# A change to a kernel

A Trainium2 kernel in raw Bass for eight cores. Each change is traced through the code before it is run; then its result is given, and at the end why.

## The inputs

From the reference program:

~~~python
D_MODEL = 1024
BATCH = 1
SEQ = 1024
DEPTH = 1
EPS = 1e-6
CONV_DIM = 512
CONV_WIDTH = 31
NSA_HEADS = 8
NSA_KV_HEADS = 2
HEAD_DIM = 64
NSA_GROUP = NSA_HEADS // NSA_KV_HEADS
NSA_Q_DIM = NSA_HEADS * HEAD_DIM
NSA_KV_DIM = NSA_KV_HEADS * HEAD_DIM
CMP_LEN = 32
CMP_STRIDE = 16
CMP_HIDDEN = 128
SEL_BLOCK = 64
SEL_TOPK = 16
WINDOW = 512
Q_BLOCK = 128
FORCE_SCORE = 1e4
LRU_DIM = 512
LRU_HEADS = 8
LRU_BLOCK = LRU_DIM // LRU_HEADS
LRU_CONV_WIDTH = 4
LRU_C = 8.0
FFN_DIM = ((-(-8 * D_MODEL // 3)) + 255) // 256 * 256
IN_SIZES = [2 * CONV_DIM, NSA_Q_DIM, 6 * NSA_KV_DIM, 3 * NSA_HEADS, LRU_DIM, LRU_DIM]
IN_DIM = sum(IN_SIZES)
IN_SPLITS = [int(v) for v in np.cumsum(IN_SIZES)[:-1]]
N_BRANCH = 3
kernel_name = "hybrid_conv_nsa_rglru_adaln"
~~~

The reference program's inputs, by name, type and shape, before any split over the cores:

~~~text
x: float32 [1, 1024, 1024]
c: float32 [1, 1024]
w_mod: float32 [1, 1024, 6144]
b_mod: float32 [1, 6144]
norm_mix: float32 [1, 1024]
norm_ffn: float32 [1, 1024]
w_in: float32 [1, 1024, 3352]
conv_w_dw: float32 [1, 31, 512]
conv_b_dw: float32 [1, 512]
conv_ln_g: float32 [1, 512]
conv_ln_b: float32 [1, 512]
conv_w_out: float32 [1, 512, 1024]
nsa_pe_k: float32 [1, 32, 64]
nsa_w_ck1: float32 [1, 2048, 128]
nsa_w_ck2: float32 [1, 128, 64]
nsa_pe_v: float32 [1, 32, 64]
nsa_w_cv1: float32 [1, 2048, 128]
nsa_w_cv2: float32 [1, 128, 64]
nsa_w_out: float32 [1, 512, 1024]
lru_w_conv: float32 [1, 4, 512]
lru_b_conv: float32 [1, 512]
lru_w_a: float32 [1, 8, 64, 64]
lru_b_a: float32 [1, 512]
lru_w_x: float32 [1, 8, 64, 64]
lru_b_x: float32 [1, 512]
lru_lam: float32 [1, 512]
lru_w_out: float32 [1, 512, 1024]
w_merge: float32 [1, 1024, 3072]
b_merge: float32 [1, 3072]
w_out: float32 [1, 1024, 1024]
w_ffn_in: float32 [1, 1024, 5632]
w_ffn_out: float32 [1, 2816, 1024]
final_norm: float32 [1024]
~~~

## The kernel

This version passes the check below. Parts that the changes do not touch are left out, as marked.

~~~python
from contextlib import ExitStack
import numpy as np
import concourse.bass as bass
from concourse import mybir
F32 = mybir.dt.float32
F32R = mybir.dt.float32r
ALU = mybir.AluOpType
ACT = mybir.ActivationFunctionType
NCORES = 8
P = 128
S = 1024
D = 1024
KT = D // P
NB = S // P
OWN = S - P
HW = 512
EPS = 1e-6
CONV = 512
CC = CONV // P
TAPS = 31
HALO = TAPS - 1
NCV = P + HALO
LTAPS = 4
HD = 64
HEADS = 8
GROUP = 4
CMP_LEN, CMP_STRIDE = 32, 16
NL = CMP_LEN // 2
NCMP = (S - CMP_LEN) // CMP_STRIDE + 1
WIN = 512
KW = WIN + P
# ... lines 32 to 35 left out
SLOPES = [2.0 ** (-8.0 * (h + 1) / HEADS) for h in range(HEADS)]
KB = 1024
C_Q = 2 * CONV
C_KV = C_Q + HEADS * HD
C_GATE = C_KV + 6 * P
C_LX = C_GATE + 3 * HEADS
# ... lines 42 to 46 left out
for _name, _len in (("valid", NB), ("keep", NB), ("b_sc0", KT), ("b_sh0", KT), ("norm_mix", KT), ("b_sc2", KT),
                    ("b_sh2", KT), ("b_g1", KT), ("b_g2", KT), ("norm_ffn", KT), ("conv_b", CC), ("ln_g", CC), ("ln_b", CC), ("lru_b", CC),
                    ("lru_ba", CC), ("lru_bx", CC), ("lam", CC), ("conv_w", CC * TAPS), ("lru_w", CC * LTAPS),
                    ("pe_k", NL), ("pe_v", NL)):
    COL[_name] = (_n, _len)
    _n += _len
NCOL = _n
# ... lines 54 to 61 stand in the diff
UNITS += [f"wo{h}{k}" for h in range(2) for k in QK]
for _i in range(NF + 2):
    if _i < NF:
        UNITS += [f"fi{_i}{k}" for k in QK]
# ... lines 66 to 76 stand in the diff
    for u in units:
        if u == AT["fi00"]:
            more = list(range(n, n + extra))
            ring = more + ring if extra_first else ring + more
        i = ring.pop(0)
        ring.append(i)
        slot[u] = i
# ... lines 84 to 86 left out
        last[i] = u
    return slot, before, count
RAW_SLOT, RAW_BEFORE, RAW_COUNT = slots(range(len(UNITS)), NRL, NRLX, True)
HI_SLOT, HI_BEFORE, _ = slots(SPLIT, NHI, NHIX, False)
MOD_REST = (("sc2", 4), ("sh2", 3), ("g1", 2), ("g2", 5))
NMP = 3
def build(nc):
    def dram(name, shape, kind="ExternalInput"):
        return nc.dram_tensor(name, shape, F32, kind=kind).ap()
    x_d = dram("x", [S, D])
    cols_d = dram("cols", [P, NCOL])
    units_d = dram("units", [PE_USED[-1], P, UW])
    wgate_d = dram("w_gate", [P, KT * 3 * HEADS])
# ... lines 100 to 105 left out
    wax_d = dram("w_ax", [CC, P, 2 * P])
    out_d = dram("out", [P, D], "ExternalOutput")
    ctx = ExitStack()
    with ctx:
        def at(name, shape, dt, kb):
            return nc.alloc_sbuf_tensor_at(name, shape, dt, offset=16512 + int(kb * KB))
        def sem(name):
            return ctx.enter_context(nc.semaphore(name))
        PS = ctx.enter_context(nc.psum_tensor("PS", [P, 8, HW], F32))
        flat = PS[:].rearrange("p b n -> p (b n)")
        HH = at("HH", [P, KT, S], F32R, 0)
        HL = at("HL", [P, KT, S], F32R, 32)
        RAWU = at("RAWU", [P, NRL, UW], F32, 64)
        LOU = at("LOU", [P, NRL, UW], F32R, 64)
        HIU = at("HIU", [P, NHI, UW], F32R, 100)
        RAWX = at("RAWX", [P, NRLX, UW], F32, 176)
        LOX = at("LOX", [P, NRLX, UW], F32R, 176)
        HIX = at("HIX", [P, NHIX, UW], F32R, 128)
        HPL = at("HPL", [P, KT, S], F32, 32)
        X = at("X", [P, NB, D], F32, 0)
        JUNK = at("JUNK", [P, D], F32, 60)
        XT = at("XT", [P, KT, S], F32, 128)
# ... lines 128 to 130 left out
        LXT = at("LXT", [P, CC, S], F32, 128)
        XR = at("XR", [P, 2, S], F32, 144)
        RA = at("RA", [P, S], F32, 152)
        RI = at("RI", [P, S], F32, 156)
        VST = at("VST", [P, S], F32, 166.5)
        VWT = at("VWT", [P, KW], F32, 170.5)
        V = at("V", [P, NB + KW // P, P], F32, 173)
        ST = at("ST", [P, NL, NCMP], F32, 179.5)
        ST2 = at("ST2", [P, NL, 2 * NCMP + 1], F32, 183.5)
        BS = at("BS", [P, S], F32, 192)
        BW = at("BW", [P, KW], F32, 196)
# ... lines 142 to 151 stand in the diff
        QTOK = at("QTOK", [P, HW], F32, 17.5)
        QS = at("QS", [P, GROUP, P], F32, 19.5)
        KALL = at("KALL", [P, S + KW], F32, 160)
        KH = at("KH", [P, S + KW], F32R, 153)
        KL = at("KL", [P, S + KW], F32R, 160)
        QH = at("QH", [P, GROUP, P], F32R, 166.5)
        QL = at("QL", [P, GROUP, P], F32R, 17.5)
# ... lines 159 to 161 left out
        LGTOK = at("LGTOK", [P, HW], F32, 38.5)
        LGG = at("LGG", [P, CC, P], F32, 40.5)
# ... lines 164 to 166 left out
        TMP = at("TMP", [P, HW], F32, 38.5)
        YN = at("YN", [P, CC, P], F32, 140)
        CSQ = at("CSQ", [P, CC, P], F32, 142)
# ... lines 170 to 185 left out
        CO = 203.25
# ... lines 187 to 189 left out
        KC = at("KC", [P, HD], F32, CO + 2.25)
        VC = at("VC", [P, P], F32, CO + 2.5)
        GT = at("GT", [P, 3 * HEADS], F32, CO + 3)
        W2 = at("W2", [P, 2, HD], F32, CO + 3.125)
        ONES = at("ONES", [P, P], F32, CO + 3.625)
        WG = at("WG", [P, KT, 3 * HEADS], F32, 169)
# ... lines 196 to 223 left out
        raw_loaded = [sem(f"raw_loaded{i}") for i in range(NRL + NRLX)]
# ... lines 225 to 235 left out
        def unit_used(name):
            return s["w_mm"], PE_USED[AT[name]]
        def slot_free(eng, name, before):
            u = AT[name]
            if u in before:
# ... lines 241 to 243 left out
                else:
                    eng.wait_ge(*unit_used(last))
            elif u >= AT["fi00"]:
                eng.wait_ge(*unit_used("out_nsa11"))
        def raw(name):
            i = RAW_SLOT[AT[name]]
            return RAWU[:, i, :] if i < NRL else RAWX[:, i - NRL, :]
# ... lines 251 to 256 left out
        def wait_raw(eng, name):
            eng.wait_ge(raw_loaded[RAW_SLOT[AT[name]]], 16 * RAW_COUNT[AT[name]])
        def make_hi(act, name):
            wait_raw(act, name)
            slot_free(act, name, HI_BEFORE)
            act.activation(high_half(name), raw(name), ACT.Copy).then_inc(s["w_hi"], 1)
# ... lines 263 to 305 left out
        SMALL_COL = {job: 3 * HW + P * (2 + i) for u in SMALL for i, job in enumerate(SMALL[u])}
# ... lines 307 to 313 left out
        def _(sp):
# ... lines 315 to 328 left out
            def load_unit(name):
                slot_free(sp, name, RAW_BEFORE)
                src = modr_d[int(name[3]), int(name[4])] if name.startswith("mod") else units_d[PE_USED[AT[name]] - 1]
                sp.dma_start(raw(name), src).then_inc(raw_loaded[RAW_SLOT[AT[name]]], 16)
# ... lines 333 to 336 left out
            def load_mod_row(v, r):
# ... lines 338 to 340 left out
                else:
                    sp.wait_ge(s["lru_done"], CC)
                sp.dma_start(MP[n % NMP][:], modr_d[v, r]).then_inc(mp_loaded[n % NMP], 16)
            def load_b_merge(n):
                if n:
                    sp.wait_ge(s["fill_used"], FILL_AT["gate", BRANCH[n - 1], 1] + 1)
                else:
                    sp.wait_ge(*unit_used("a3"))
                    sp.wait_ge(s["own_ready"], 1)
# ... lines 350 to 358 left out
                        load_mod0(b, (i,))
                load_unit(f"lx{b}")
            for b in range(2, 4):
                load_mod0(b)
                load_unit(f"lx{b}")
            sp.dma_start(W2[:].rearrange("p a b -> p (a b)"), w2_d).then_inc(s["w2_loaded"], 16)
            load_wax(0)
# ... lines 366 to 372 stand in the diff
            for k in QK:
                load_unit(f"q{k}")
            sp.wait_ge(*unit_used("a3"))
            sp.wait_ge(s["own_ready"], 1)
            load_b_merge(0)
            fill_units = UNITS[AT["gate_lru00"]:AT["out_nsa00"]]
            for name in fill_units[0:8]:
# ... lines 380 to 392 left out
            sp.dma_start(XO[:], x_t[NB - 1]).then_inc(s["xo_loaded"], 16)
            for u in range(AT["wo00"], len(UNITS)):
                load_unit(UNITS[u])
            sp.wait_ge(*unit_used("wo13"))
            sp.dma_start(FNB[:], fnorm_d.partition_broadcast(P)).then_inc(s["fn_loaded"], 16)
            for h in range(2):
                sp.wait_ge(s["fin_row"], h + 1)
                sp.dma_start(out_d[:, h * HW:(h + 1) * HW], OUTR[:, h * HW:(h + 1) * HW]).then_inc(s["out_stored"], 16)
            sp.wait_ge(s["out_stored"], 32)
        @block.gpsimd
        def _(pool):
# ... lines 404 to 417 left out
            for o, n, b in ((BS[:], [[1, S]], -OWN), (BW[:], [[1, KW]], -WIN), (BC[:, 0:NCMP], [[CMP_STRIDE, NCMP]], CMP_LEN - 1 - OWN)):
# ... lines 419 to 421 left out
            pool.affine_select(out=BW[:], in_=BW[:], compare_op=ALU.is_ge, fill=NEG, base=-1, pattern=[[1, KW]],
                               channel_multiplier=-1).then_inc(s["table_made"], 1)
        @block.scalar
        def _(act):
            hi = lambda name: make_hi(act, name)
# ... lines 427 to 434 left out
            def turned_x(i):
                if i < HALF:
                    act.wait_ge(s["xt_mm"], i + 1)
                    act.activation(XT[:, :, i * P:(i + 1) * P], x_banks(i), ACT.Copy).then_inc(s["xt_out_act"], 1)
                else:
                    act.wait_ge(s["xt_mm"], HALF + 2 * (i - HALF) + 2)
                    act.activation(XT[:, 4:8, i * P:(i + 1) * P], x_half_bank(i, 1), ACT.Copy).then_inc(s["xt_out_act"], 1)
            def h_high(b, half):
# ... lines 443 to 446 left out
                for k in (2 * b, 2 * b + 1):
                    act.activation(HH[:, k, ps], XT[:, k, ps], ACT.Identity, bias=GSH0[:, k:k + 1],
                                   scale=GSC0[:, k:k + 1]).then_inc(s["h_hi"], 1)
# ... lines 450 to 471 left out
            hi("lx1")
# ... lines 473 to 477 left out
            for b in (2, 3):
                hi(f"lx{b}")
                h_high(b, 0)
                h_high(b, 1)
            hi("kc")
            hi("vc")
            act.wait_ge(s["lam_abs"], 1)
            act.activation(SPT[2], SPT[1], ACT.Exp, scale=-1.0).then_inc(s["lam_exp"], 1)
            act.wait_ge(s["h_lo"], 2 * KT)
            for c in range(CC):
                if c < CC - 1:
                    act.wait_ge(s["lx_mm"], c + 1)
                else:
                    act.wait_ge(*unit_used("lx3"))
                act.activation(LXT[:, c, :].rearrange("p (h n) -> p h n", h=2), PS[:, c:8:4, :], ACT.Copy).then_inc(s["lx_out"], 1)
            def put(dst, bank, n, done, out):
                act.wait_ge(*done)
                act.activation(dst, flat[:, HW * bank:HW * bank + n], ACT.Copy).then_inc(s[out], 1)
            def put_window(dst, done, out):
                act.wait_ge(*done)
                act.activation(dst.rearrange("p (h n) -> p h n", h=2), PS[:, 4:6, 0:KW // 2], ACT.Copy).then_inc(s[out], 1)
            def lru_r(c):
                act.wait_ge(s["r_mm"], c + 1)
                if c == 0:
                    act.wait_ge(s["halved"], 1)
                if c:
                    act.wait_ge(s["lru_done"], c)
                act.activation(RA[:], PS[:, 6:8, :], ACT.Tanh, bias=col("lru_ba", c), scale=0.5).then_inc(s["r_out"], 1)
            def lru_i(c):
                act.wait_ge(s["i_mm"], c + 1)
                act.activation(RI[:], PS[:, 6:8, :], ACT.Tanh, bias=col("lru_bx", c), scale=0.5).then_inc(s["i_out"], 1)
                act.wait_ge(s["r_out"], c + 1)
                act.wait_ge(s["sp_ready"], 2)
                act.activation(LXT[:, c, :], RA[:], ACT.Tanh, bias=SP4[:, c:c + 1], scale=SP4[:, c:c + 1]).then_inc(s["lru_tanh"], 1)
                act.activation(RA[:], RA[:], ACT.Exp, bias=NSP4[:, c:c + 1], scale=NSP4[:, c:c + 1]).then_inc(s["lru_exp"], 1)
            def lru_root(c):
                act.wait_ge(s["lru_v"], c + 1)
                act.activation(LXT[:, c, :], LXT[:, c, :], ACT.Sqrt, scale=0.25).then_inc(s["lru_sqrt"], 1)
            def cross(a):
                act.wait_ge(s["st_ready"], 5 * a + 5)
                for g in range(2):
                    o = 1 - g
                    act.dma_start(ST2[o * HD:(o + 1) * HD, :, g * NCMP:(g + 1) * NCMP], ST[g * HD:(g + 1) * HD]).then_inc(s["st_crossed"], 16)
            def hidden(a):
                b = 2 * a
                act.wait_ge(*unit_used("w1" + "kv"[a] + "1"))
                act.activation(CB[:, a:a + 1], PS[:, b, 2 * NCMP:2 * NCMP + 1], ACT.Copy).then_inc(s["cb_ready"], 1)
                act.wait_ge(s["cb_ready"], a + 1)
                if a:
                    act.wait_ge(s["cout_mm"], 1)
                act.activation(HID[:], PS[:, b, 0:2 * NCMP].rearrange("p (g n) -> p g n", g=2), ACT.Gelu_apprx_tanh,
# ... lines 529 to 584 stand in the diff
            act.wait_ge(s["gate_mm"], 1)
            act.activation(GT[:], PS[:, 3, 0:3 * HEADS], ACT.Tanh, scale=0.5).then_inc(s["gate_out"], 1)
            act.wait_ge(s["qt_mm"], 1)
            act.wait_ge(s["const_set"], 11)
            for j in range(GROUP):
                act.activation(QS[:, j, :], PS[:, 1, j * P:(j + 1) * P], ACT.Copy, scale=QSC[:, j:j + 1]).then_inc(s["qs_ready"], 1)
            act.wait_ge(s["cv_ready"], 2)
            for heads in Q_PARTS:
                act.wait_ge(s["qs_ready"], heads.stop)
                js = slice(heads.start, heads.stop)
                act.activation(QH[:, js], QS[:, js], ACT.Copy).then_inc(s["att_hi"], 1)
            def exps(u):
# ... lines 597 to 599 left out
                for n, (a, e) in enumerate(((0, S), (S, S + KW), (S + KW, S + KW + NCMP))):
                    act.activation(PB[:, b, a:e], PB[:, b, a:e], ACT.Exp, bias=NM[b][:, n:n + 1], scale=slope,
                                   accum_out=DEN[b][:, n:n + 1]).then_inc(s["att_ex"], 1)
            def turned_p(u, k):
# ... lines 604 to 608 left out
                act.activation(PT[:, q % 2, 0:n, :].rearrange("p a b -> p (a b)"),
                               PS[:, 4 + TI[u, k] % 2, 0:n * P], ACT.Copy).then_inc(s["att_ev"], 1)
            def turned_o(u):
                act.wait_ge(s["att_tg"], OI[u] + 1)
                act.activation(YN[:, u // 2, :], PS[:, 4 + OI[u] % 2, 0:P], ACT.Copy).then_inc(s["att_ev"], 1)
            def merge_gate(n):
                act.wait_ge(s["fill_used"], FILL_AT["gate", BRANCH[n], 1] + 1)
                act.activation(GM[:, n, :], GM[:, n, :], ACT.Tanh, scale=0.5).then_inc(s["gm_ready"], 1)
            MERGE_GATE_AT = (2, 4, 7)
            exps(0)
            for u in range(NST):
                turned_p(u, 0)
                turned_p(u, 1)
                if u == 5:
                    act.wait_ge(s["small_used"], SMALL_AT["sum",] + 1)
                    act.wait_ge(s["merged_step"], 1)
                    act.activation(CSQ[:], CACC[:], ACT.Square).then_inc(s["ln_sq"], 1)
# ... lines 626 to 634 left out
                if u == 6:
                    act.wait_ge(s["ln_norm"], CC)
                    act.activation(CSQ[:], CACC[:], ACT.Tanh).then_inc(s["ln_tanh"], 1)
# ... lines 638 to 640 left out
            act.activation(G1B[:], PS[:, 2:4, :], ACT.Copy, scale=0.5).then_inc(s["g1_ready"], 1)
# ... lines 642 to 644 left out
            act.activation(G2B[:], PS[:, 0:2, :], ACT.Copy).then_inc(s["g2_ready"], 1)
            for h in range(2):
                act.wait_ge(s["mt_mm"], h + 1)
                act.activation(MT[:, 4 * h:4 * h + 4, :].rearrange("p a b -> p (a b)"), PS[:, 2 + h, :], ACT.Copy).then_inc(s["m_out"], 1)
# ... lines 649 to 657 left out
            for k in range(KT):
                if k % 4 == 0:
                    act.wait_ge(s["x2t_mm"], k // 4 + 1)
                act.activation(HT2[:, k, :], PS[:, 4 + k // 4, (k % 4) * P:(k % 4 + 1) * P], ACT.Identity,
                               bias=GSH2[:, k:k + 1], scale=GSC2[:, k:k + 1]).then_inc(s["h2_plain"], 1)
                if k % 2 == 1:
                    act.wait_ge(s["h2_plain"], k + 1)
                    act.activation(H2H[:, k - 1:k + 1, :], HT2[:, k - 1:k + 1, :], ACT.Copy).then_inc(s["h2_hi"], 1)
            for k in QK:
                hi(f"fi1{k}")
            def silu(i):
                act.wait_ge(*unit_used(f"fi{i}3"))
# ... lines 670 to 672 left out
            def f_high(i):
                act.wait_ge(s["ft_mm"], i + 1)
                if i >= 2:
                    act.wait_ge(*unit_used(f"fo{i - 2}1"))
                act.activation(FH[:, i % 2].rearrange("p a b -> p (a b)"), PS[:, 2 + i % 2, 0:FB], ACT.Copy).then_inc(s["f_hi"], 1)
# ... lines 678 to 694 left out
        def _(pe):
# ... lines 696 to 742 left out
            for k in range(KT):
                ins = lx_products(CC - 1, k, 1)
                if k % 2 == 1:
                    ins.then_inc(s["w_mm"], 1)
            def chan(unit, spans, done=None):
                wh, wl = halves(unit, KT)
                wait_unit(pe, unit)
                for out, a, n in spans:
                    i = 0
                    for w, h in ((wh, HH), (wl, HH), (wh, HL)):
                        for k in range(KT):
                            last = pe.matmul(out, w[:, k, :], h[:, k, a:a + n], start=(i == 0), stop=(i == 3 * KT - 1))
                            i += 1
                last.then_inc(s["w_mm"], 1)
            def full(bank):
                return [(PS[:, bank + h, :], h * HW, HW) for h in range(2)]
            def windowed(bank):
                n = KW // 2
                return [(PS[:, bank + h, 0:n], OWN - WIN + h * n, n) for h in range(2)]
            def lru_gate(a, c):
                if a == 0:
                    pe.wait_ge(wax_loaded[c % 2], 16 * (c // 2 + 1))
                    if c == 0:
                        pe.wait_ge(s["lx_out"], CC)
                    else:
                        pe.wait_ge(s["i_out"], c)
                    pe.wait_ge(s["xr_ready"], c + 1)
                else:
                    pe.wait_ge(s["r_out"], c + 1)
                for half in range(2):
                    last = pe.matmul(PS[:, 6 + half, :], WAX[:, c % 2, a, :], XR[:, c % 2, half * HW:(half + 1) * HW], start=True, stop=True)
                last.then_inc(s["i_mm" if a else "r_mm"], 1)
            def compress_in(a):
                names = [f"w1{'kv'[a]}{i}" for i in range(2)]
                w = [raw(name).rearrange("p (l n) -> p l n", l=NL // 2) for name in names]
# ... lines 778 to 781 left out
                for l in range(NL):
                    last = pe.matmul(PS[:, 2 * a, 0:2 * NCMP + 1], w[l // 8][:, l % 8, :], ST2[:, l, :],
                                     start=(l == 0), stop=(l == NL - 1))
                    if l % 8 == 7:
                        last.then_inc(s["w_mm"], 1)
            def compress_out(a):
                pe.wait_ge(s["hid_ready"], a + 1)
                if a == 0:
                    pe.wait_ge(s["w2_loaded"], 16)
                for g in range(2):
                    if a == 0:
                        last = pe.matmul(PS[g * HD:(g + 1) * HD, 1, P:P + NCMP], W2[:, 0, :], HID[:, g, :], start=True, stop=True)
# ... lines 794 to 799 stand in the diff
            chan("vc", full(2))
            lru_gate(1, 0)
            chan("ks", full(4))
            lru_gate(0, 1)
            pe.wait_ge(s["ks_out"], 1)
            chan("vs", full(4))
            lru_gate(1, 1)
            compress_in(0)
# ... lines 808 to 843 stand in the diff
                    for i, k in enumerate(ks):
                        terms += [(ha, wh, i, k, cols), (hb, wh, i, k, cols), (ha, wl, i, k, cols)]
                e = len(terms) if e is None else e
                last = None
                for n in range(a, e):
                    h, w, i, k, cols = terms[n]
                    last = pe.matmul(out, h[:, k, :], w[:, i, cols], start=(n == 0), stop=(n == len(terms) - 1))
                return last
            every = slice(0, HW)
            def by_two(out, name, ha, hb, n):
# ... lines 854 to 882 stand in the diff
            for j in range(GROUP):
                last = pe.transpose(PS[:, 1, j * P:(j + 1) * P], QTOK[:, j * P:(j + 1) * P], IDENT[:])
            last.then_inc(s["qt_mm"], 1)
            def scores(u):
                j, g = divmod(u, 2)
                r = slice(g * HD, (g + 1) * HD)
                q = QS[r, j, :]
# ... lines 890 to 895 left out
                for a in range(0, S + KW, HW):
                    cols = slice(a, min(a + HW, S + KW))
                    for n, (x, y) in enumerate(((qh, KH), (qh, KL), (ql, KH))):
                        pe.matmul(flat[:, cols], x, y[r, cols], start=(n == 0), stop=(n == 2))
                pe.matmul(PS[:, 3, P:P + NCMP], q, KC[r, 0:NCMP], start=True, stop=True).then_inc(s["att_sc"], 1)
            def turn_p(u, k):
# ... lines 902 to 904 left out
                for i, (br, kt, a) in enumerate(TILES[4 * k:4 * k + 4]):
                    n = NCMP if br == 2 else P
                    last = pe.transpose(PS[0:n, 4 + t % 2, i * P:(i + 1) * P], PB[:, u % 2, a:a + n], IDENT[:])
                last.then_inc(s["att_tg"], 1)
            def values(u, k):
# ... lines 910 to 913 left out
                for n in range(4 * k, min(4 * k + 4, len(TILES))):
                    br, kt, a = TILES[n]
                    m = NCMP if br == 2 else P
                    v = VC[0:m, g * HD:(g + 1) * HD] if br == 2 else V[:, kt + NB * br, g * HD:(g + 1) * HD]
# ... lines 918 to 924 left out
            def out_products(out, b, h):
                y = {"lru": HS, "conv": CACC, "nsa": YN}[b]
                for i in range(2):
                    whole_two(out, f"out_{b}{h}", y, i, CC)
            def fill(job, part):
                kind = job[0]
                if part == 0:
                    if FILL_AT[job]:
                        pe.wait_ge(s["fill_used"], FILL_AT[job])
# ... lines 934 to 940 stand in the diff
                    out_products(PS[:, 7, :], *job[1:])
                    return
            def small(u):
                pe.wait_ge(s["att_mx"], u + 2)
                for job in SMALL[u]:
                    kind, a = job[0], SMALL_COL[job]
                    if kind == "sum":
                        pe.wait_ge(s["conv_step"], CC * TAPS)
                    else:
                        pe.wait_ge(s["ln_sq"], 1)
                    src = CACC if kind == "sum" else CSQ
                    for c in range(CC):
                        last = pe.matmul(flat[:, a:a + P], ONES[:], src[:, c, :], start=(c == 0), stop=(c == CC - 1))
                last.then_inc(s["small_mm"], 1)
            def spread(v, bank, mm):
                pe.wait_ge(s["g_diag"], v + 1)
                pe.wait_ge(s["const_set"], 1)
                for h in range(2):
                    last = pe.matmul(PS[:, bank + h, :], ONES[:], DIAG[v][:, 4 * h:4 * h + 4, :].rearrange("p a b -> p (a b)"), start=True, stop=True)
# ... lines 960 to 964 left out
            pe.wait_ge(s["lg_out"], 1)
            scores(0)
            pe.wait_ge(s["lg_gelu"], 1)
            for u in range(NST):
# ... lines 969 to 993 left out
                for job in jobs[1:]:
                    fill(job, 0)
# ... lines 996 to 1041 left out
            def ffn_out(i):
# ... lines 1043 to 1046 left out
                for m, (f, h) in enumerate(order):
# ... lines 1048 to 1052 left out
                    if m % 2 == 1:
                        last.then_inc(s["w_mm"], 1)
# ... lines 1055 to 1062 left out
        def _(dve):
            main = Chain(dve, s["dve_step"])
            link = main.link
            low = lambda name: make_low(dve, name)
# ... lines 1067 to 1101 left out
            def h_plain(b, half):
# ... lines 1103 to 1105 left out
                for k in (2 * b, 2 * b + 1):
                    dve.tensor_scalar(HPL[:, k, ps], XT[:, k, ps], GSC0[:, k:k + 1], GSH0[:, k:k + 1], ALU.mult, ALU.add).then_inc(s["h_plain"], 1)
            def h_low(b, half):
                ps = positions(half)
                for k in (2 * b, 2 * b + 1):
# ... lines 1111 to 1113 left out
                    dve.tensor_tensor(HL[:, k, ps], HPL[:, k, ps], HH[:, k, ps].bitcast(F32), ALU.subtract).then_inc(s["h_lo"], 1)
# ... lines 1115 to 1176 left out
            link(dve.tensor_scalar(z, e, 2.0, None, ALU.add))
# ... lines 1178 to 1181 left out
            for n in range(17, 1, -2):
                link(dve.scalar_tensor_tensor(p, p, 1.0 / n, z2, ALU.add, ALU.mult))
            link(dve.scalar_tensor_tensor(p, p, 1.0, z, ALU.add, ALU.mult))
            link(dve.tensor_scalar(z, SPT[0], 0.0, None, ALU.max))
            link(dve.scalar_tensor_tensor(p, p, 2.0, z, ALU.mult, ALU.add))
# ... lines 1187 to 1190 left out
            def lru_conv(c):
# ... lines 1192 to 1194 left out
                xr_chain.link(dve.tensor_tensor(tail, tail, col("valid", 0, NB).unsqueeze(2).to_broadcast([P, NB, LTAPS - 1]), ALU.mult))
                w = lambda n: col("lru_w", c * LTAPS + n)
                xr_chain.link(dve.tensor_scalar(xr, x0, w(LTAPS - 1), col("lru_b", c), ALU.mult, ALU.add))
                for sh in range(1, LTAPS):
                    ins = dve.scalar_tensor_tensor(xr[:, sh:S], x0[:, 0:S - sh], w(LTAPS - 1 - sh), xr[:, sh:S], ALU.mult, ALU.add)
# ... lines 1200 to 1205 left out
            def lru_scan(c, between=None):
                lk = lru_chain.link
                x0, xr = LXT[:, c, :], XR[:, c % 2, :]
                dve.wait_ge(s["i_out"], c + 1)
                lk(dve.scalar_tensor_tensor(RI[:], RI[:], 1.0, xr, ALU.add, ALU.mult))
                dve.wait_ge(s["lru_exp"], c + 1)
                lk(dve.tensor_tensor(xr, RA[:], RA[:], ALU.mult))
                dve.scalar_tensor_tensor(x0, xr, 1.0, x0, ALU.add, ALU.mult).then_inc(s["lru_v"], 1)
                first = RA[:].rearrange("p (b t) -> p b t", t=P)[:, :, 0]
                lk(dve.tensor_tensor(first, first, col("keep", 0, NB), ALU.mult))
                if between:
                    between()
                dve.wait_ge(s["lru_sqrt"], c + 1)
                lk(dve.tensor_tensor(RI[:], RI[:], x0, ALU.mult))
                lk(dve.tensor_tensor_scan(xr, RA[:], RI[:], 0.0, ALU.mult, ALU.add))
                dve.tensor_copy(HS[:, c, :], xr[:, OWN:S]).then_inc(s["lru_done"], 1)
            def stage(a):
                if a:
                    dve.wait_ge(*unit_used("w1k1"))
                else:
                    dve.wait_ge(*unit_used("kc"))
                for g in range(2):
                    r = slice(g * HD, (g + 1) * HD)
                    src = flat[r, 2 * HW * a:2 * HW * a + S].rearrange("p (c l o) -> p o l c", o=2, l=NL // 2)
                    for o, dst in ((g, ST2[r, :, g * NCMP:(g + 1) * NCMP]), (1 - g, ST[r])):
                        for h in range(2):
                            ins = dve.tensor_copy(dst[:, h * NL // 2:(h + 1) * NL // 2, :], src[:, o, :, h:h + NCMP])
                        ins.then_inc(s["st_ready"], 1)
                dve.tensor_copy(ST2[:, :, 2 * NCMP], col("pe_" + "kv"[a], 0, NL)).then_inc(s["st_ready"], 1)
# ... lines 1235 to 1241 stand in the diff
                dve.tensor_scalar(dst[:, :, HALO:], dst[:, :, HALO:], 0.5, None, ALU.mult).then_inc(s["cv_masked"], 1)
                dve.tensor_scalar(dst[:, :, 0:HALO], dst[:, :, 0:HALO], col("valid", NB - 2), 0.5, ALU.mult, ALU.mult).then_inc(s["cv_masked"], 1)
                dve.wait_ge(s["cv_masked"], 2 * n + 2)
            def taps(pair, a, e):
                for t in range(a, e):
                    for i in range(2):
                        n, c = 2 * (pair * TAPS + t) + i, 2 * pair + i
                        src, w = CVI[:, c, t:t + P], col("conv_w", c * TAPS + t)
                        if t == 0:
                            ins = dve.tensor_scalar(CACC[:, c, :], src, w, col("conv_b", c), ALU.mult, ALU.add)
                        else:
                            dve.wait_ge(s["conv_step"], n - 1)
                            ins = dve.scalar_tensor_tensor(CACC[:, c, :], src, w, CACC[:, c, :], ALU.mult, ALU.add)
                        ins.then_inc(s["conv_step"], 1)
            def mod_row(v, k):
                n = KT * v + k
                if v == 0:
                    w = raw(f"mod{v}{k}")
                    wait_raw(dve, f"mod{v}{k}")
# ... lines 1261 to 1268 left out
            def spread_diagonal(n):
                dve.wait_ge(s["mp_used"], KT * (n + 3))
                dve.tensor_tensor(DIAG[n][:], IDENT[:].unsqueeze(1).to_broadcast([P, KT, P]),
                                  GCOL[n].unsqueeze(2).to_broadcast([P, KT, P]), ALU.mult).then_inc(s["g_diag"], 1)
            def mod_rows(v, first, last):
                for k in range(first, last):
                    mod_row(v, k)
# ... lines 1276 to 1287 stand in the diff
            bc = BC[:, 0:8 * (NB - 1)].rearrange("p (b t) -> p b t", t=8)
            dve.tensor_tensor(bs, bs, NEGB.unsqueeze(2).to_broadcast([P, NB, P]), ALU.add)
            dve.tensor_tensor(bw, bw, NEGB[:, NB - KW // P:].unsqueeze(2).to_broadcast([P, KW // P, P]), ALU.add)
# ... lines 1291 to 1323 stand in the diff
                dve.wait_ge(s["att_hi"], part + 2)
                js = slice(Q_PARTS[part].start, Q_PARTS[part].stop)
                dve.tensor_tensor(QL[:, js], QS[:, js], QH[:, js].bitcast(F32), ALU.subtract).then_inc(s["att_lo"], 1)
            taps(0, 22, 24)
            q_low(0)
            taps(0, 24, TAPS)
            att = Chain(dve, s["att_step"])
            dve.wait_ge(s["gate_out"], 1)
            att.link(dve.tensor_scalar(GT[:], GT[:], 0.5, 0.5, ALU.mult, ALU.add))
            def maxima(u):
# ... lines 1334 to 1338 left out
                for n, (o, ps, bias) in enumerate((
                        (PB[:, b, 0:S], flat[:, 0:S], BS[:]),
                        (PB[:, b, S:S + KW], flat[:, S:S + KW], BW[:]),
                        (PB[:, b, S + KW:S + KW + NCMP], PS[:, 3, P:P + NCMP], BC[:, 0:NCMP]))):
                    dve.tensor_tensor_reduce(o, ps, bias, 1.0, -3e38, ALU.add, ALU.max, NM[b][:, n:n + 1]).then_inc(s["att_mxd"], 1)
# ... lines 1344 to 1352 left out
            def outputs(u):
# ... lines 1354 to 1360 left out
                att.link(dve.scalar_tensor_tensor(o, PS[:, 6, HD:2 * HD], r[:, 1:2], o, ALU.mult, ALU.add))
                dve.scalar_tensor_tensor(o, PS[:, 6, 2 * HD:3 * HD], r[:, 2:3], o, ALU.mult, ALU.add).then_inc(s["att_oo"], 1)
            merged = Chain(dve, s["merged_step"])
            def add_branch(n, h, ps, signal=None):
                cs = slice(h * HW, (h + 1) * HW)
                dve.wait_ge(s["gm_ready"], n + 1)
                if n == 0:
                    merged.link(dve.scalar_tensor_tensor(MERGED[:, cs], GM[:, n, cs], 1.0, ps, ALU.add, ALU.mult))
# ... lines 1369 to 1371 left out
                merged.link(dve.scalar_tensor_tensor(TMP[:], GM[:, n, cs], 1.0, ps, ALU.add, ALU.mult))
                if signal:
                    dve.sem_inc(s[signal], 1)
                merged.link(dve.tensor_tensor(MERGED[:, cs], MERGED[:, cs], TMP[:], ALU.add))
            def used(job):
                kind = job[0]
                if kind == "gate":
                    dve.wait_ge(*unit_used(f"gate_{job[1]}{job[2]}3"))
                else:
                    dve.wait_ge(*unit_used(f"out_{job[1]}{job[2]}1"))
                if kind == "gate":
                    n, h = BRANCH.index(job[1]), job[2]
                    cs = slice(h * HW, (h + 1) * HW)
                    dve.wait_ge(s["bm_loaded"], 16 * (n + 1))
                    dve.tensor_tensor(GM[:, n, cs], PS[:, 7, :], BM[:, cs], ALU.add).then_inc(s["fill_used"], 1)
                if kind == "out":
                    add_branch(BRANCH.index(job[1]), job[2], PS[:, 7, :], "fill_used")
            def small_used(u):
                n = SMALL_AT[SMALL[u][0]] + 1
                dve.wait_ge(s["small_mm"], n)
                for job in SMALL[u]:
                    kind, a = job[0], SMALL_COL[job]
# ... lines 1394 to 1403 left out
            for u in range(NST):
                if u < NST - 1:
                    maxima(u + 1)
                if u == 0:
                    dve.wait_ge(s["lg_gelu"], 1)
                    dve.wait_ge(s["lru_done"], CC)
                    dve.tensor_tensor(HS[:], HS[:], LGG[:], ALU.mult).then_inc(s["y_full"], 1)
                if u == 7:
                    dve.wait_ge(s["ln_tanh"], 1)
                    dve.scalar_tensor_tensor(CACC[:], CSQ[:], 1.0, CACC[:], ALU.add, ALU.mult).then_inc(s["ln_silu"], 1)
                if u < 4:
                    taps(1, TAPS_FIRST + u * TAPS_STEP, TAPS_FIRST + (u + 1) * TAPS_STEP)
                if u == 6:
                    dve.wait_ge(s["ln_rstd"], 1)
                    link(dve.tensor_tensor(CACC[:], CACC[:], RS[:].unsqueeze(1).to_broadcast([P, CC, P]), ALU.mult))
                    for c in range(CC):
                        dve.tensor_scalar(CACC[:, c, :], CACC[:, c, :], col("ln_g", c), col("ln_b", c), ALU.mult, ALU.add).then_inc(s["ln_norm"], 1)
# ... lines 1421 to 1432 left out
            for h in range(2):
                dve.wait_ge(*unit_used(f"out_nsa{h}1"))
# ... lines 1435 to 1439 left out
            for h in range(2):
                cs = slice(h * HW, (h + 1) * HW)
                dve.wait_ge(*unit_used(f"wo{h}3"))
                link(dve.tensor_tensor(X1[:, cs], PS[:, 4 + h, :], G1B[:, cs], ALU.mult))
                dve.tensor_tensor(X1[:, cs], X1[:, cs], XO[:, cs], ALU.add).then_inc(s["x1_ready"], 1)
# ... lines 1445 to 1477 left out
            for h in range(2):
                cs = slice(h * HW, (h + 1) * HW)
                dve.wait_ge(*unit_used(f"fo{NF - 1}{h}"))
                link(dve.tensor_tensor(OUTR[:, cs], PS[:, 6 + h, :], G2B[:, cs], ALU.mult))
                dve.tensor_tensor(X1[:, cs], X1[:, cs], OUTR[:, cs], ALU.add).then_inc(s["fin_ready"], 1)
# ... lines 1483 to 1553 left out
    for core in range(NCORES):
# ... lines 1555 to 1571 left out
~~~

## The check

Each version is built for the chip and then run in the instruction-level simulator with its race detector on. The run must end, and the outputs must be finite and agree with the reference within bounds. A version can fail by a data race, a semaphore race, a deadlock, NaN or inf, wrong values, a read of memory that it has not written, or a refusal by the build. The simulator fills memory that was never written with NaN and refuses most reads of bytes that still belong to an earlier tile.

## Change 1, to the kernel above

~~~diff
--- before.py
+++ after.py
@@ -54,8 +54,8 @@
 UW = 1024
 QK = range(4)
 UNITS = [f"lx{k}" for k in QK] + ["kc", "vc", "mod00", "mod01", "ks", "mod02", "mod03", "vs", "mod04", "mod05"]
-UNITS += ["w1k0", "w1k1", "kw", "vw", "mod06", "mod07", "w1v0", "w1v1"]
-UNITS += ["g0", "g1", "a0", "a1", "g2", "g3", "a2", "a3"]
+UNITS += ["w1k0", "w1k1", "kw", "vw", "mod06", "mod07", "g0", "g1", "a0", "a1"]
+UNITS += ["w1v0", "w1v1", "g2", "g3", "a2", "a3"]
 UNITS += [f"lg{k}" for k in QK] + [f"q{k}" for k in QK]
 UNITS += [f"gate_{b}{h}{k}" for b in BRANCH for h in range(2) for k in QK]
 UNITS += [f"out_{b}{h}{k}" for b in BRANCH for h in range(2) for k in range(2)]
@@ -66,11 +66,11 @@
     if _i >= 2:
         UNITS += [f"fo{_i - 2}{f}" for f in range(2)]
 AT = {name: u for u, name in enumerate(UNITS)}
-WHOLE = ("w1", "mod", "lg", "q", "gate_", "out_", "wo")
+WHOLE = ("w1", "mod", "g", "a", "lg", "q", "out_", "wo")
 SPLIT = [u for u, name in enumerate(UNITS) if not name.startswith(WHOLE)]
 PE_USED = np.cumsum([not name.startswith("mod") for name in UNITS]).tolist()
-NRL, NHI = 9, 6
-NRLX, NHIX = 4, 4
+NRL, NHI = 9, 4
+NRLX, NHIX = 4, 5
 def slots(units, n, extra, extra_first):
     slot, before, count, last = {}, {}, {}, {}
     ring = list(range(n))
@@ -142,10 +142,10 @@
         BC = at("BC", [P, 64], F32, 198.5)
         HID = at("HID", [P, 2, NCMP], F32, 198.75)
         SG = at("SG", [P, CC, NCV], F32, 166.5)
-        CVI = at("CVI", [P, CC, NCV], F32, 187.5)
-        CACC = at("CACC", [P, CC, P], F32, 190)
+        CVI = at("CVI", [P, CC, NCV], F32, 128)
+        CACC = at("CACC", [P, CC, P], F32, 130.5)
         HS = at("HS", [P, CC, P], F32, 201.25)
-        OWNH = at("OWNH", [P, KT, P], F32, 179.5)
+        OWNW = at("OWNW", [P, KT, NCV], F32, 116)
         BM = at("BM", [P, D], F32, 58.5)
         PB = at("PB", [P, 2, 1728], F32, 0)
         PT = at("PT", [P, 2, 4, P], F32, 13.5)
@@ -366,7 +366,7 @@
             load_wax(1)
             for u in range(AT["kc"], AT["q0"]):
                 load_unit(UNITS[u])
-                if UNITS[u] in ("w1v1", "g1"):
+                if UNITS[u] in ("w1k1", "g1"):
                     load_wax(2 + (UNITS[u] == "g1"))
             sp.wait_ge(s["vt_mm"], 2)
             sp.dma_start(WG[:].rearrange("p k n -> p (k n)"), wgate_d).then_inc(s["wg_loaded"], 16)
@@ -529,56 +529,53 @@
                                bias=CB[:, a:a + 1]).then_inc(s["hid_ready"], 1)
             def gate_sigmoid(n):
                 act.wait_ge(*unit_used(f"g{2 * n + 1}"))
-                act.wait_ge(s["vt_mm"], 2)
-                src = PS[:, 4:6, 0:NCV]
-                act.activation(SG[:, 2 * n:2 * n + 2, :], src, ACT.Tanh, scale=0.5).then_inc(s["g_out"], 1)
+                if n == 0:
+                    act.wait_ge(s["vw_out"], 1)
+                a = (0, 5)[n] * HW
+                act.activation(SG[:, 2 * n:2 * n + 2, :].rearrange("p c n -> p (c n)"), flat[:, a:a + 2 * NCV], ACT.Tanh, scale=0.5).then_inc(s["g_out"], 1)
+            def keep_v(n):
+                act.wait_ge(s["vt_mm"], n + 1)
+                if n == 0:
+                    act.activation(V[:, 0:NB, :], PS[:, 4:6, :], ACT.Copy).then_inc(s["vt_out"], 1)
+                else:
+                    act.activation(V[:, NB:, :].rearrange("p k n -> p (k n)"), flat[:, 4 * HW:4 * HW + KW], ACT.Copy).then_inc(s["vt_out"], 1)
             hi("ks")
+            lru_r(0)
             hi("vs")
-            lru_r(0)
             cross(0)
             lru_i(0)
             put(KALL[:, 0:S], 4, S, unit_used("ks"), "ks_out")
+            lru_root(0)
             hi("kw")
-            lru_root(0)
+            hi("vw")
             lru_r(1)
             put(VST[:], 4, S, unit_used("vs"), "vs_out")
-            hi("vw")
             lru_i(1)
             hidden(0)
             put_window(KALL[:, S:], unit_used("kw"), "kw_out")
-            hi("g0")
+            act.wait_ge(s["cout_mm"], 1)
+            act.activation(KC[:, 0:NCMP], PS[:, 1, P:P + NCMP], ACT.Copy).then_inc(s["kvc_ready"], 1)
             lru_root(1)
             lru_r(2)
             cross(1)
             put_window(VWT[:], unit_used("vw"), "vw_out")
-            hi("g1")
-            act.wait_ge(s["cout_mm"], 1)
-            act.activation(KC[:, 0:NCMP], PS[:, 1, P:P + NCMP], ACT.Copy).then_inc(s["kvc_ready"], 1)
             lru_i(2)
-            hi("a0")
-            act.wait_ge(s["vt_mm"], 1)
-            act.activation(V[:, 0:NB, :], PS[:, 4:6, :], ACT.Copy).then_inc(s["vt_out"], 1)
-            hi("a1")
-            act.wait_ge(s["vt_mm"], 2)
-            act.activation(V[:, NB:, :].rearrange("p k n -> p (k n)"), flat[:, 4 * HW:4 * HW + KW], ACT.Copy).then_inc(s["vt_out"], 1)
+            keep_v(0)
+            gate_sigmoid(0)
             lru_root(2)
+            lru_r(3)
             hidden(1)
-            hi("g2")
-            lru_r(3)
-            gate_sigmoid(0)
+            keep_v(1)
             lru_i(3)
-            hi("g3")
             act.wait_ge(s["cout_mm"], 2)
             act.activation(VC[0:NCMP, :], PS[0:NCMP, 3, P:2 * P], ACT.Copy).then_inc(s["kvc_ready"], 1)
-            hi("a2")
-            hi("a3")
             lru_root(3)
             gate_sigmoid(1)
             act.wait_ge(*unit_used("a3"))
             act.wait_ge(s["own_ready"], 1)
+            put(LGTOK[:], 0, HW, unit_used("lg3"), "lg_out")
             act.wait_ge(s["lru_done"], CC)
             act.activation(KH[:], KALL[:], ACT.Copy).then_inc(s["att_hi"], 1)
-            put(LGTOK[:], 0, HW, unit_used("lg3"), "lg_out")
             act.wait_ge(s["lgt_mm"], 1)
             act.activation(LGG[:].rearrange("p a b -> p (a b)"), PS[:, 4, :], ACT.Gelu_apprx_tanh).then_inc(s["lg_gelu"], 1)
             put(QTOK[:], 2, HW, unit_used("q3"), "q_out")
@@ -794,6 +791,15 @@
                     else:
                         last = pe.matmul(PS[0:NCMP, 3, P + g * HD:P + (g + 1) * HD], HID[:, g, :], W2[:, 1, :], start=True, stop=True)
                 last.then_inc(s["cout_mm"], 1)
+            def conv_pair(kind, n, bank):
+                for h in range(2):
+                    name = f"{kind}{2 * n + h}"
+                    wait_raw(pe, name)
+                    w = raw(name).rearrange("p (k n) -> p k n", k=KT)
+                    a = HW * bank + NCV * h
+                    for k in range(KT):
+                        last = pe.matmul(flat[:, a:a + NCV], w[:, k, :], OWNW[:, k, :], start=(k == 0), stop=(k == KT - 1))
+                    last.then_inc(s["w_mm"], 1)
             pe.wait_ge(s["lx_out"], 2)
             chan("kc", full(0))
             lru_gate(0, 0)
@@ -808,36 +814,29 @@
             pe.wait_ge(s["vs_out"], 1)
             chan("kw", windowed(4))
             lru_gate(0, 2)
+            compress_out(0)
             pe.wait_ge(s["kw_out"], 1)
             chan("vw", windowed(4))
-            compress_out(0)
+            pe.wait_ge(s["own_ready"], 1)
+            conv_pair("g", 0, 0)
             lru_gate(1, 2)
             pe.wait_ge(s["vw_out"], 1)
             for k in range(NB):
                 last = pe.transpose(PS[:, 4 + k // 4, (k % 4) * P:(k % 4 + 1) * P], VST[:, k * P:(k + 1) * P], IDENT[:])
             last.then_inc(s["vt_mm"], 1)
+            pe.wait_ge(s["kvc_ready"], 1)
+            conv_pair("a", 0, 1)
+            lru_gate(0, 3)
             compress_in(1)
-            lru_gate(0, 3)
             pe.wait_ge(s["vt_out"], 1)
             for k in range(KW // P):
                 last = pe.transpose(PS[:, 4 + k // 4, (k % 4) * P:(k % 4 + 1) * P], VWT[:, k * P:(k + 1) * P], IDENT[:])
             last.then_inc(s["vt_mm"], 1)
-            for n in range(2):
-                if n:
-                    pe.wait_ge(s["g_out"], 1)
-                else:
-                    pe.wait_ge(s["vt_out"], 2)
-                for h in range(2):
-                    chan(f"g{2 * n + h}", [(PS[:, 4 + h, 0:NCV], OWN - HALO, NCV)])
-                if n == 0:
-                    compress_out(1)
-                    lru_gate(1, 3)
-                if n:
-                    pe.wait_ge(s["i_out"], CC)
-                else:
-                    pe.wait_ge(s["kvc_ready"], 1)
-                for h in range(2):
-                    chan(f"a{2 * n + h}", [(PS[:, (0, 6)[n] + h, 0:NCV], OWN - HALO, NCV)])
+            lru_gate(1, 3)
+            compress_out(1)
+            pe.wait_ge(s["vt_out"], 2)
+            conv_pair("g", 1, 5)
+            conv_pair("a", 1, 4)
             def rows(out, parts, ha, hb, a=0, e=None):
                 terms = []
                 for (wh, wl), ks, cols in parts:
@@ -854,29 +853,29 @@
                 wait_unit(pe, f"{name}{n}")
                 parts = [(halves(f"{name}{i}", 2), (2 * i, 2 * i + 1), every) for i in QK]
                 rows(out, parts, ha, hb, 6 * n, 6 * n + 6).then_inc(s["w_mm"], 1)
-            def whole_two(out, name, h, n, nk):
+            def whole_two(out, name, h, n, nk, first=0):
                 wait_raw(pe, f"{name}{n}")
                 w = raw(f"{name}{n}").rearrange("p (k n) -> p k n", k=2)
                 for i in range(2):
                     k = 2 * n + i
-                    last = pe.matmul(out, h[:, k, :], w[:, i, :], start=(k == 0), stop=(k == nk - 1))
+                    last = pe.matmul(out, h[:, k, first:first + P], w[:, i, :], start=(k == 0), stop=(k == nk - 1))
                 last.then_inc(s["w_mm"], 1)
             pe.wait_ge(s["own_ready"], 1)
             pe.wait_ge(s["kvc_ready"], 2)
             pe.wait_ge(s["cv_ready"], 1)
             for n in QK:
-                whole_two(PS[:, 0, :], "lg", OWNH, n, KT)
+                whole_two(PS[:, 0, :], "lg", OWNW, n, KT, HALO)
             for n in QK:
-                whole_two(PS[:, 2, :], "q", OWNH, n, KT)
+                whole_two(PS[:, 2, :], "q", OWNW, n, KT, HALO)
                 if n == 1:
                     pe.wait_ge(s["lg_out"], 1)
-                    pe.wait_ge(s["g_out"], 2)
+                    pe.wait_ge(s["cv_ready"], 2)
                     for j in range(CC):
                         last = pe.transpose(PS[:, 4, j * P:(j + 1) * P], LGTOK[:, j * P:(j + 1) * P], IDENT[:])
                     last.then_inc(s["lgt_mm"], 1)
             pe.wait_ge(s["wg_loaded"], 16)
             for k in range(KT):
-                last = pe.matmul(PS[:, 3, 0:3 * HEADS], OWNH[:, k, :], WG[:, k, :], start=(k == 0), stop=(k == KT - 1))
+                last = pe.matmul(PS[:, 3, 0:3 * HEADS], OWNW[:, k, HALO:], WG[:, k, :], start=(k == 0), stop=(k == KT - 1))
             last.then_inc(s["gate_mm"], 1)
             pe.wait_ge(s["q_out"], 1)
             pe.wait_ge(s["cv_ready"], 1)
@@ -934,7 +933,7 @@
                     else:
                         pe.wait_ge(s["cv_ready"], 2)
                 if kind == "gate":
-                    whole_two(PS[:, 7, :], f"gate_{job[1]}{job[2]}", OWNH, part, KT)
+                    whole_two(PS[:, 7, :], f"gate_{job[1]}{job[2]}", OWNW, part, KT, HALO)
                     return
                 if kind == "out":
                     pe.wait_ge(s["y_full" if job[1] == "lru" else "ln_silu"], 1)
@@ -1235,7 +1234,8 @@
             def conv_values(n):
                 dve.wait_ge(*unit_used(f"a{2 * n + 1}"))
                 dve.wait_ge(s["g_out"], n + 1)
-                src = PS[:, (0, 6)[n]:(2, 8)[n], 0:NCV]
+                a = (1, 4)[n] * HW
+                src = flat[:, a:a + 2 * NCV].rearrange("p (c n) -> p c n", c=2)
                 dst = CVI[:, 2 * n:2 * n + 2, :]
                 dve.scalar_tensor_tensor(dst, SG[:, 2 * n:2 * n + 2, :], 1.0, src, ALU.add, ALU.mult).then_inc(s["cv_ready"], 1)
                 dve.wait_ge(s["cv_ready"], n + 1)
@@ -1276,12 +1276,13 @@
             def ffn_scale():
                 dve.wait_ge(s["mp_used"], KT)
                 link(dve.tensor_tensor(GSC2, GSC2, col("norm_ffn", 0, KT), ALU.mult))
+            dve.tensor_tensor(OWNW[:], HH[:, :, OWN - HALO:S].bitcast(F32), HL[:, :, OWN - HALO:S].bitcast(F32), ALU.add).then_inc(s["own_ready"], 1)
             lru_conv(0)
             low("ks")
             lru_conv(1)
-            mod_rows(0, 0, 4)
             low("vs")
             stage(0)
+            mod_rows(0, 0, 4)
             dve.wait_ge(s["table_made"], 1)
             bs = BS[:].rearrange("p (b t) -> p b t", t=P)
             bw = BW[:].rearrange("p (b t) -> p b t", t=P)
@@ -1291,33 +1292,20 @@
             link(dve.tensor_tensor(bc, bc, NEGB[:, 0:NB - 1].unsqueeze(2).to_broadcast([P, NB - 1, 8]), ALU.add))
             dve.wait_ge(s["const_set"], 11)
             link(dve.tensor_tensor(ROWOK, ROWOK, col("valid", NB - 2), ALU.max))
-            low("kw")
-            mod_rows(0, 4, 6)
-            lru_scan(0)
-            low("vw")
+            def window_lows():
+                low("kw")
+                low("vw")
+            lru_scan(0, window_lows)
             lru_conv(2)
-            mod_rows(0, 6, 8)
-            low("g0")
+            mod_rows(0, 4, 8)
             lru_scan(1, lambda: stage(1))
-            low("g1")
             lru_conv(3)
-            low("a0")
             ffn_scale()
-            low("a1")
-            lru_scan(2)
-            low("g2")
-            low("g3")
-            dve.wait_ge(*unit_used("w1v1"))
-            dve.tensor_tensor(OWNH[:], HH[:, :, OWN:S].bitcast(F32), HL[:, :, OWN:S].bitcast(F32), ALU.add).then_inc(s["own_ready"], 1)
-            def conv_first():
-                conv_values(0)
-                low("a2")
-                low("a3")
-                taps(0, 0, 6)
-            lru_scan(3, conv_first)
-            taps(0, 6, 11)
+            lru_scan(2, lambda: conv_values(0))
+            taps(0, 0, 8)
+            lru_scan(3, lambda: taps(0, 8, 14))
             conv_values(1)
-            taps(0, 11, 22)
+            taps(0, 14, 22)
             dve.wait_ge(s["att_hi"], 1)
             dve.tensor_tensor(KL[:], KALL[:], KH[:].bitcast(F32), ALU.subtract).then_inc(s["att_lo"], 1)
             def q_low(part):
~~~

### Trace

1. Hunks in order.
 - UNITS: g0, g1, a0, a1 move ahead of w1v0, w1v1.
 - WHOLE gains "g" and "a"; NHI 6→4, NHIX 4→5.
 - CVI moves to 128, CACC to 130.5; OWNH becomes OWNW (158 columns) at 116.
 - The `load_wax(2)` trigger moves to w1k1.
 - ACT: new order, `keep_v`, `gate_sigmoid` on banks 0 and 5; the hi calls for g and a go.
 - PE: `conv_pair` in banks 0, 1, 5, 4; the g/a loop with its `i_out` and `g_out` waits goes.
 - `whole_two` gains an offset; the LGTOK transposes wait `cv_ready` 2.
 - DVE: `conv_values` sources, OWNW made first, lows and taps reordered.

2. Unit order against `w_mm`. PE issues lx, kc, vc, ks, vs, `compress_in(0)`, kw, vw, g0, g1, a0, a1, `compress_in(1)`, g2, g3, a2, a3, lg, q. The new list without mod is the same, so `PE_USED` thresholds stay true. Each `conv_pair` unit and each w1 half increments once.

3. Raw ring, nine slots. Index 9 (mod02) follows lx0. w1k1 (15) follows mod00, kw (16) mod01, vw (17) ks, g0 (20) vs, g1 (21) mod04, a0 (22) mod05, a1 (23) w1k0, w1v0 (24) w1k1, w1v1 (25) kw, g2 (26) vw, a3 (29) g0. Does moving `mod_rows(0,0,4)` after `stage(0)` block w1k1? DVE needs low ks, low vs and kc used first; those units are indices 8, 11 and 4, all loaded earlier. No cycle. mod04 to mod07 are read after `lru_scan(0)`, before g1 is needed.

4. High ring, four slots. SPLIT now begins lx0–3, kc, vc, ks, vs, kw, vw. kc waits for lx0 used, vw for vc used. ACT calls `hi("kc")` after every `h_high`, and the last lx products use their own bank, so they need no `lx_out`. The DVE order of its early lows is left out; printed lines show no cycle. "gate_" still matches "g".

5. ACT/DVE/PE cycle, first trip. `lru_scan(0, window_lows)` increments `lru_v` before low kw and low vw. ACT runs `lru_root(0)`, `hi("kw")`, `hi("vw")`, then `lru_r(1)`, which waits `lru_done` 1. The lows need the his, which precede that wait. vw's raw slot needs ks used; PE did ks before vs. Then `lru_gate(1,1)` gets `r_out` 2. Closed.

6. Middle trip. `lru_scan(1)` runs `stage(1)`, needing w1k1 used: `compress_in(0)` follows `lru_gate(1,1)`. `lru_root(1)` now follows the KC copy, which needs `cout_mm` 1; PE reaches `compress_out(0)` after `lru_gate(0,2)`, needing `i_out` 2 and `xr_ready` 3, both issued earlier. `load_wax(2)` needs only the first gate pair. Closed.

7. Last trips. `lru_scan(2)` contains `conv_values(0)`: a1 used and `g_out` 1. ACT performs `gate_sigmoid(0)` before `lru_root(2)`; PE's a0/a1 need `kvc_ready` 1, already set, and g0/g1 need `own_ready`, the first new DVE operation. `lru_r(3)` wants `lru_done` 3, then `hidden(1)` wants w1v1, which PE issues after `lru_gate(0,3)`. `lru_gate(1,3)` needs `r_out` 4, issued before. `load_wax(3)` sits after g1 and needs the second gate pair, not a later unit. `lru_scan(3)` has only taps between. No cycle.

8. PSUM bank by bank. The Trainium skill's PSUM page says two engines on one bank and quadrant collide even at different columns.
 - Bank 0: g0/g1 follow `compress_out(0)`, which waited `hid_ready` 1, after ACT read CB and HID there.
 - Bank 1: a0/a1 wait `kvc_ready` 1, after the KC read; `stage(0)` read it still earlier.
 - Bank 5: g2/g3 wait `vt_out` 2; `keep_v(1)` covers 640 columns, banks 4 and 5. Bank 4 for a2/a3 is covered by the same wait.
 - lg in bank 0 waits `cv_ready` 1, which implies `g_out` 1. The LGTOK transposes in bank 4 wait `cv_ready` 2, after `conv_values(1)` read it.
 Two groups of 158 columns share a bank; h=0 finishes before h=1 starts, so the second start clears bits nobody accumulates on again. 316 columns fit 512.

9. Removed `i_out` CC wait. Does a fill reach bank 7 while `lru_i(3)` reads it? `fill` waits `cv_ready` 2, and `conv_values(1)` comes after `lru_scan(3)`, which waited `i_out` 4. Ordered transitively.

10. SBUF. HIU ends at 116. OWNW is 8·158·4 = 5056 bytes, ending below 121, where only old HIU slots 4 and 5 stood in the printed list. CVI is 2528 bytes, 128 to 130.47; CACC ends at 132.5. Both lie in LXT chunks 0 and 1, finished in scans 0 and 1, whose ACT writes DVE waited on through `lru_sqrt`. HIX slots wait for `out_nsa11`, after CACC's last matmul use; the fifth reaches 148 over XR, dead by then. Buffers in lines 170–185 are not printed, so overlap with them cannot be judged.

11. OWNW's read. HL is DVE's own output; is completion established? The long `link` chain on SPT is printed between and waits on later DVE steps; ScalarE and VectorE are strict FIFO by the skill's tensor-engine page. Its helper calls are partly left out. HH was already awaited by the subtraction. Columns 866 to 1023 give 158, and HALO offset 30 gives own tokens 896 to 1023; `30:158` stays in bounds. Raw F32 with F32 OWNW is a legal pair.

12. SG at 166.5 overlaps VST: `gate_sigmoid(0)` follows `keep_v(0)`, which waited `vt_mm` 1. WG at 169 is loaded after `vt_mm` 2. LGTOK at 38.5 lies in HL and is written after a3 and `own_ready`, so both HL readers are done.

13. Taps run 0–8, 8–14, 14–22, 22–24, 24–31 without gap, with `conv_step` waits unchanged. The FFN high ring shrinks from ten to nine slots; fi30 follows fi11 and fi33 follows fi20, and PE issues fi2 before fo0, though ACT's placement of those calls is left out.

14. No printed line yields a fault. The riskiest new access is CVI/CACC over LXT, closed by `lru_sqrt` and DVE order; what remains is unseen overlays between 128 and 148. The forecast is a pass.

Verdict before the run: it passes the check (chance of passing: 75 in 100).

### Result

The version passed the check. It also gave the right result on a Trainium2 chip.

## Why change 1 passed

A near version failed with a data race:

~~~text
RaceCondition: Single-core race (core 0)
WRITE(CVI_77) without proper synchronization with prior op READ(ST2_71) which is PE instruction #625, but this WRITE is only synchronized with PE instructions through #614.
Prior Instruction I-2002 :  PE Matmult out=[dt.float32@PS_set+1024:[[4096, 128], [1, 127]]] in=[dt.float32@ST2_71_set+1016:[[2032, 128], [1, 127]], dt.float32@RAWU_51_set+7168:[[9216, 128], [1, 128]]] start_tensor_calc=False stop_tensor_calc=False tile_size=(128, 128) tile_position=(0, 0) 
[cut]
~~~

From that version to this one:

~~~diff
--- before.py
+++ after.py
@@ -143,6 +143,6 @@
         HID = at("HID", [P, 2, NCMP], F32, 198.75)
         SG = at("SG", [P, CC, NCV], F32, 166.5)
-        CVI = at("CVI", [P, CC, NCV], F32, 187.5)
-        CACC = at("CACC", [P, CC, P], F32, 190)
+        CVI = at("CVI", [P, CC, NCV], F32, 128)
+        CACC = at("CACC", [P, CC, P], F32, 130.5)
         HS = at("HS", [P, CC, P], F32, 201.25)
         OWNW = at("OWNW", [P, KT, NCV], F32, 116)
~~~

The easiest place to break was the conv input buffer. ST2 starts at 183.5 and holds 16 × 127 floats, 8128 bytes, so it ends near 191.44. The old CVI at 187.5 lies inside it, starting at ST2's element 1024. That was safe in the passing kernel: `conv_values(0)` came after `dve.wait_ge(*unit_used("w1v1"))`, the last matmul of `compress_in(1)`. The change removes that wait, issues a0/a1 before `compress_in(1)`, and calls `conv_values(0)` inside `lru_scan(2)`, where its PE wait is only for a1.

The near version shows the result. The prior read is at ST2 offset 1016 = 8 × 127, so l = 8, the first slice reaching element 1024; its output at PS offset 1024 is bank 2, hence `compress_in(1)`. After a1 come two gate matmuls and l = 0 to 8, eleven in all, which matches #614 to #625.

`CVI = at("CVI", [P, CC, NCV], F32, 128)` takes CVI off ST2, and CACC moves to 130.5. Both now lie in LXT chunks 0 and 1. `lru_scan(0)` and `lru_scan(1)` precede on DVE; each waits `lru_sqrt` and links its last read of its chunk. The rule, two accesses to the same bytes by different engines, at least one of them a write, must be ordered, comes from the message.

The trace in hindsight. The forecast was right. Step 10 decided it: it placed CVI and CACC over LXT chunks 0 and 1 and closed them with the scans and `lru_sqrt`. It did not see that the old place at 187.5 lay inside ST2, which is what the move answers. Steps 4, 6 and 7 rest partly on left-out lines (early lows, `load_wax`); step 11 leans on helper calls partly left out; step 13 leaves ACT's placement of the FFN calls open. The passes in the simulator and on a chip settle for this version the unseen overlays of steps 10 and 14.

To carry over. When reordering makes a buffer's first write earlier, list by bytes which other buffers share its place, and check whether the waits that remain still cover their last readers, here ST2's matmuls in `compress_in(1)`.
